# MoE weight stream and wide-expert matmuls: float32r hi/lo split for the 128-row experts, with resized weight, split and activation buffers

A Trainium2 kernel in Tile, reviewed for correctness before it was run.

## The reference

~~~python
import jax, jax.numpy as jnp
from jax import lax
import numpy as np
D_MODEL = 1024
BATCH = 1
SEQ = 256
DEPTH = 2
D_MIX = D_MODEL
N_ATTN_HEADS = 8
HEAD_DIM = 64
D_ATTN = N_ATTN_HEADS * HEAD_DIM
D_LRU = D_MIX - D_ATTN
N_LRU_BLOCKS = 8
LRU_BLOCK = D_LRU // N_LRU_BLOCKS
CONV_WIDTH = 4
LRU_C = 8.0
DILATED_PATTERNS = ((128, 1), (512, 4), (2048, 16))
N_BUCKETS = 32
MAX_DISTANCE = 2048
D_IN = 3 * D_ATTN + 2 * D_LRU
D_FF_DENSE = 2816
N_EXPERTS = 8
TOP_K = 2
D_FF_EXPERT = 3584
N_DENSE = (DEPTH + 1) // 2
N_MOE = DEPTH // 2
DEEPNORM_ALPHA = (2.0 * DEPTH) ** 0.25
DEEPNORM_BETA = (8.0 * DEPTH) ** -0.25
LN_EPS = 1e-5
RMS_EPS = 1e-6
NEG_INF = -1e30
kernel_name = 'hybrid_rglru_dilated_attn_moe'
f32 = jnp.float32
def _t5_bucket(dist):
    max_exact = N_BUCKETS // 2
    d = np.maximum(dist, 1).astype(np.float32)
    large = max_exact + (np.log(d / max_exact) / np.log(MAX_DISTANCE / max_exact)
                         * (N_BUCKETS - max_exact)).astype(np.int32)
    large = np.minimum(large, N_BUCKETS - 1)
    return np.where(dist < max_exact, dist, large).astype(np.int32)
def _dilated_window_attention(q, k, v, rel_bias, window, dilation):
    B, S, H, Dh = q.shape
    nk = window // dilation
    L = S // dilation
    nb = -(-L // nk)
    Lp = nb * nk
    def by_residue(t):
        t = t.reshape(B, L, dilation, H, Dh).transpose(0, 2, 1, 3, 4)
        return jnp.pad(t, ((0, 0), (0, 0), (0, Lp - L), (0, 0), (0, 0)))
    def kv_windows(t):
        t = jnp.pad(by_residue(t), ((0, 0), (0, 0), (nk, 0), (0, 0), (0, 0)))
        t = t.reshape(B, dilation, nb + 1, nk, H, Dh)
        return jnp.concatenate([t[:, :, :-1], t[:, :, 1:]], axis=3)
    qb = by_residue(q).reshape(B, dilation, nb, nk, H, Dh)
    kw = kv_windows(k)
    vw = kv_windows(v)
    qi = np.arange(nk)[:, None]
    kj = np.arange(2 * nk)[None, :]
    delta = qi + nk - kj
    band = (delta >= 0) & (delta <= nk)
    nonneg = (np.arange(nb)[:, None, None] > 0) | (kj >= nk)[None]
    valid = jnp.asarray(band[None] & nonneg)
    bucket = _t5_bucket(np.clip(delta, 0, nk) * dilation)
    bias = jnp.transpose(rel_bias.astype(f32)[bucket], (2, 0, 1))
    s = jnp.einsum('brnqhc,brnkhc->brnhqk', qb.astype(f32), kw.astype(f32)) * (HEAD_DIM ** -0.5) + bias
    s = jnp.where(valid[:, None], s, NEG_INF)
    lse = jax.nn.logsumexp(s, axis=-1)
    p = jnp.exp(s - lse[..., None])
    o = jnp.einsum('brnhqk,brnkhc->brnqhc', p.astype(v.dtype), vw)
    def back(t):
        t = jnp.swapaxes(t[:, :, :L], 1, 2)
        return t.reshape((B, S) + t.shape[3:])
    o = back(o.reshape(B, dilation, Lp, H, Dh))
    lse = back(jnp.swapaxes(lse, 3, 4).reshape(B, dilation, Lp, H))
    return o, lse
def _mixture_of_dilations(q, k, v, rel_bias):
    outs, lses = [], []
    for window, dilation in DILATED_PATTERNS:
        o, l = _dilated_window_attention(q, k, v, rel_bias, window, dilation)
        outs.append(o.astype(f32))
        lses.append(l)
    w = jax.nn.softmax(jnp.stack(lses), axis=0)
    return jnp.einsum('pbsh,pbshc->bshc', w, jnp.stack(outs))
def _rglru_branch(u, gate, conv_w, conv_b, w_a, b_a, w_x, b_x, lru_lambda):
    B, S, C = u.shape
    u = lax.conv_general_dilated(u, conv_w, window_strides=(1,), padding=[(CONV_WIDTH - 1, 0)],
                                 dimension_numbers=('NWC', 'WIO', 'NWC'),
                                 feature_group_count=C) + conv_b
    ub = u.reshape(B, S, N_LRU_BLOCKS, LRU_BLOCK)
    r = jax.nn.sigmoid(jnp.einsum('bsgi,gij->bsgj', ub, w_a).reshape(B, S, C) + b_a).astype(f32)
    i = jax.nn.sigmoid(jnp.einsum('bsgi,gij->bsgj', ub, w_x).reshape(B, S, C) + b_x).astype(f32)
    log_a = -LRU_C * r * jax.nn.softplus(-lru_lambda.astype(f32))
    a = jnp.exp(log_a)
    beta = jnp.sqrt(-jnp.expm1(2.0 * log_a)) * (i * u.astype(f32))
    def combine(left, right):
        a_l, b_l = left
        a_r, b_r = right
        return a_l * a_r, a_r * b_l + b_r
    _, h = lax.associative_scan(combine, (a, beta), axis=1)
    return jax.nn.gelu(gate.astype(f32)) * h
def _rms_norm(t, g):
    t = t.astype(f32)
    return t * lax.rsqrt(jnp.mean(t * t, axis=-1, keepdims=True) + RMS_EPS) * g.astype(f32)
def _layer_norm(t, g, b):
    tf = t.astype(f32)
    mu = jnp.mean(tf, axis=-1, keepdims=True)
    var = jnp.mean(jnp.square(tf - mu), axis=-1, keepdims=True)
    y = (tf - mu) * lax.rsqrt(var + LN_EPS) * g.astype(f32) + b.astype(f32)
    return y.astype(t.dtype)
def _hybrid_mixer(x, w_in, conv_w, conv_b, w_a, b_a, w_x, b_x, lru_lambda, rel_bias,
                  g_attn, g_lru, w_out):
    B, S, _ = x.shape
    p = jnp.einsum('bsd,de->bse', x, w_in)
    q, k, v, u, gate = jnp.split(p, [D_ATTN, 2 * D_ATTN, 3 * D_ATTN, 3 * D_ATTN + D_LRU], axis=-1)
    heads = lambda t: t.reshape(B, S, N_ATTN_HEADS, HEAD_DIM)
    attn = _mixture_of_dilations(heads(q), heads(k), heads(v), rel_bias).reshape(B, S, D_ATTN)
    lru = _rglru_branch(u, gate, conv_w, conv_b, w_a, b_a, w_x, b_x, lru_lambda)
    y = jnp.concatenate([_rms_norm(attn, g_attn), _rms_norm(lru, g_lru)], axis=-1).astype(x.dtype)
    return jnp.einsum('bsm,md->bsd', y, w_out)
def _swiglu(x, w_gate, w_up, w_down):
    h = jax.nn.silu(jnp.einsum('bsd,df->bsf', x, w_gate)) * jnp.einsum('bsd,df->bsf', x, w_up)
    return jnp.einsum('bsf,fd->bsd', h, w_down)
def _moe_swiglu(x, router_w, w_gate, w_up, w_down):
    logits = jnp.einsum('bsd,de->bse', x, router_w).astype(f32)
    top_val, top_idx = lax.top_k(logits, TOP_K)
    top_p = jax.nn.softmax(top_val, axis=-1)
    comb = jnp.sum(top_p[..., None] * jax.nn.one_hot(top_idx, N_EXPERTS, dtype=f32), axis=-2)
    y = jnp.zeros(x.shape, f32)
    for e in range(N_EXPERTS):
        y = y + comb[..., e:e + 1] * _swiglu(x, w_gate[e], w_up[e], w_down[e]).astype(f32)
    return y.astype(x.dtype)
def setup_inputs(seed: int = 0) -> dict:
    key = jax.random.key(seed)
    ks = jax.random.split(key, 24)
    nrm = lambda k, shape, scale: jax.random.normal(k, shape, f32) * scale
    a0 = jax.random.uniform(ks[9], (DEPTH, D_LRU), f32, minval=0.9, maxval=0.999)
    s0 = a0 ** (1.0 / LRU_C)
    return {
        'x': nrm(ks[0], (BATCH, SEQ, D_MODEL), 1.0),
        'w_in': nrm(ks[1], (DEPTH, D_MODEL, D_IN), D_MODEL ** -0.5),
        'conv_w': nrm(ks[2], (DEPTH, CONV_WIDTH, 1, D_LRU), CONV_WIDTH ** -0.5),
        'conv_b': nrm(ks[3], (DEPTH, D_LRU), 0.01),
        'w_a': nrm(ks[4], (DEPTH, N_LRU_BLOCKS, LRU_BLOCK, LRU_BLOCK), LRU_BLOCK ** -0.5),
        'b_a': nrm(ks[5], (DEPTH, D_LRU), 0.01),
        'w_x': nrm(ks[6], (DEPTH, N_LRU_BLOCKS, LRU_BLOCK, LRU_BLOCK), LRU_BLOCK ** -0.5),
        'b_x': nrm(ks[7], (DEPTH, D_LRU), 0.01),
        'lru_lambda': jnp.log(s0) - jnp.log1p(-s0),
        'rel_bias': nrm(ks[8], (N_BUCKETS, N_ATTN_HEADS), 0.5),
        'g_attn': 1.0 + nrm(ks[10], (DEPTH, D_ATTN), 0.02),
        'g_lru': 1.0 + nrm(ks[11], (DEPTH, D_LRU), 0.02),
        'w_out': nrm(ks[12], (DEPTH, D_MIX, D_MODEL), D_MIX ** -0.5 * DEEPNORM_BETA),
        'ln1_g': 1.0 + nrm(ks[13], (DEPTH, D_MODEL), 0.02),
        'ln1_b': nrm(ks[14], (DEPTH, D_MODEL), 0.01),
        'ln2_g': 1.0 + nrm(ks[15], (DEPTH, D_MODEL), 0.02),
        'ln2_b': nrm(ks[16], (DEPTH, D_MODEL), 0.01),
        'ffn_w_gate': nrm(ks[17], (N_DENSE, D_MODEL, D_FF_DENSE), D_MODEL ** -0.5),
        'ffn_w_up': nrm(ks[18], (N_DENSE, D_MODEL, D_FF_DENSE), D_MODEL ** -0.5),
        'ffn_w_down': nrm(ks[19], (N_DENSE, D_FF_DENSE, D_MODEL), D_FF_DENSE ** -0.5 * DEEPNORM_BETA),
        'router_w': nrm(ks[20], (N_MOE, D_MODEL, N_EXPERTS), D_MODEL ** -0.5),
        'moe_w_gate': nrm(ks[21], (N_MOE, N_EXPERTS, D_MODEL, D_FF_EXPERT), D_MODEL ** -0.5),
        'moe_w_up': nrm(ks[22], (N_MOE, N_EXPERTS, D_MODEL, D_FF_EXPERT), D_MODEL ** -0.5),
        'moe_w_down': nrm(ks[23], (N_MOE, N_EXPERTS, D_FF_EXPERT, D_MODEL), D_FF_EXPERT ** -0.5 * DEEPNORM_BETA),
    }
def reference(x, w_in, conv_w, conv_b, w_a, b_a, w_x, b_x, lru_lambda, rel_bias, g_attn, g_lru,
              w_out, ln1_g, ln1_b, ln2_g, ln2_b, ffn_w_gate, ffn_w_up, ffn_w_down, router_w,
              moe_w_gate, moe_w_up, moe_w_down):
    for layer in range(DEPTH):
        m = _hybrid_mixer(x, w_in[layer], conv_w[layer], conv_b[layer], w_a[layer], b_a[layer],
                          w_x[layer], b_x[layer], lru_lambda[layer], rel_bias,
                          g_attn[layer], g_lru[layer], w_out[layer])
        x = _layer_norm(DEEPNORM_ALPHA * x + m, ln1_g[layer], ln1_b[layer])
        if layer % 2 == 0:
            j = layer // 2
            f = _swiglu(x, ffn_w_gate[j], ffn_w_up[j], ffn_w_down[j])
        else:
            j = layer // 2
            f = _moe_swiglu(x, router_w[j], moe_w_gate[j], moe_w_up[j], moe_w_down[j])
        x = _layer_norm(DEEPNORM_ALPHA * x + f, ln2_g[layer], ln2_b[layer])
    return x
_drawn_inputs = setup_inputs
def setup_inputs(seed=0):
    import zlib
    import numpy as np
    out = dict(_drawn_inputs(seed))
    spreads = {}
    factors = {'b_a': 22.949, 'b_x': 8.0, 'g_attn': 6.386, 'g_lru': 11.953}
    for name, (base, spread) in spreads.items():
        noise = np.random.default_rng([zlib.crc32(name.encode()), seed]).standard_normal(out[name].shape)
        drawn = base * np.exp(spread * noise) if base else spread * noise
        out[name] = __import__('jax').numpy.asarray(drawn.astype(out[name].dtype))
    for name, factor in factors.items():
        out[name] = (out[name] * factor).astype(out[name].dtype)
    return out
~~~

## The kernel before

This version passed the check below.

Parts that the change does not touch are left out, as marked.

~~~python
import math
from contextlib import ExitStack
import concourse.bass as bass
import concourse.tile as tile
from concourse import mybir
from concourse.bass import ds
from concourse._compat import with_exitstack
F32 = mybir.dt.float32
F32R = mybir.dt.float32r
I32 = mybir.dt.int32
AF = mybir.ActivationFunctionType
ALU = mybir.AluOpType
AX = mybir.AxisListType
P = 128
D = 1024
S = 256
H = 8
DA = 512
DIN = 2560
FD = 2816
FE = 3584
E = 8
DEPTH = 2
ALPHA = (2.0 * DEPTH) ** 0.25
LN_EPS = 1e-5
RMS_EPS = 1e-6
GELU_C = math.sqrt(2.0 / math.pi)
KC = D // P
UNSEL = 1024.0
NHI = 4
SLOT = {"wb": 0, "uc": 1, "qT": 2, "kT": 3, "rg": 4, "ig": 5, "av": 6, "th": 7, "gt": 8, "tg": 9,
        "P10": 10, "P11": 0, "vt": 4, "Lh": 5, "Ll": 6, "PTa0": 7, "PTa1": 3, "O": 10, "Ah": 2, "Al": 1,
        "xT0": 6, "xT1": 7, "setup": 9, "xf0": 0, "xf1": 9}
NM2 = 3
SEQ = (None, 3, 0, 4, 1, 5, 2, 6)
CAP = (128, 64, 128, 64, 128, 64, 64, 64)
NW_BASE = 5
NW_EXTRA = 5
LOOK = 2
class WeightStream:
    def __init__(self, tc, pool, units):
        self.nc = tc.nc
        self.units = units
        self.loaded = 0
        self.n_hi = 0
        self.n_lo = 0
        self.taken = 0
        self.w = {}
        self.hl = {}
        self.owner = {}
        self.n_split = sum(u[3] for u in units)
        self.free = [(pool, f"w{j}") for j in range(NW_BASE)]
        self.ring = {p: [(pool, f"{p}{j}") for j in range(NHI)] for p in ("hi", "lo")}
        self.first = None
        self.after = {}
        self.lent = None
    def add(self, slots):
        self.free += slots
        self._fill()
    def lend(self, slot):
        self.lent = slot
        self.add([slot])
    def shrink(self, n):
        for _ in range(n):
            self.add([self.ring[kind].pop(0) for kind in ("hi", "lo")])
    def _tile(self, slot, i, kind, dt):
        k, n = self.units[i][1]
        return slot[0].tile([P, k, n], dt, name=f"{kind}{i}", tag=slot[1])
    def _split_tile(self, i, kind):
        slot = self.ring[kind].pop(0)
        self.ring[kind].append(slot)
        return self._tile(slot, i, kind, F32R)
    def _fill(self):
        while self.free and self.loaded < len(self.units):
            self._load()
    def _load(self):
        i = self.loaded
        src, dims, scale, split = self.units[i]
        if not split:
            src = src()
        self.owner[i] = self.free.pop(0)
        w = self._tile(self.owner[i], i, "w", F32)
        self.w[i] = w
        self.loaded += 1
        if i == 0:
            for j, (a, _) in enumerate(self._parts(i)):
                self.nc.sync.dma_start(w[a], src[a])
                self.first[0](j + 1)
        elif i in (1, len(self.units) - 2, len(self.units) - 1):
            for j, (a, _) in enumerate(self._parts(i)):
                self.nc.sync.dma_start(w[a], src[a] if i == 1 else src[:, :, j])
        else:
            self.nc.sync.dma_start(w, src)
        if i in self.after:
            self.after[i]()
    def _parts(self, i):
        _, (k, n), scale, _ = self.units[i]
        if scale is not None:
            return [((slice(None), slice(j, j + 1)), scale[j]) for j in range(2)]
        if i < 2 or i >= len(self.units) - 2:
            m = 4 if i == 0 else 2
            return [((slice(None), slice(j * k // m, (j + 1) * k // m)), None) for j in range(m)]
        return [((slice(None),), None)]
    def _hi(self):
        i = self.n_hi
        while self.loaded <= i:
            self._load()
        w = self.w[i]
        hi = self._split_tile(i, "hi")
        for a, sc in self._parts(i):
            if sc is None:
                self.nc.scalar.activation(hi[a], w[a], AF.Copy)
            else:
                self.nc.scalar.activation(hi[a], w[a], AF.Copy, scale=sc)
            if i == 0:
                self.first[1](0)
        self.hl[i] = [hi]
        self.n_hi += 1
    def _lo(self, engine=None):
        i = self.n_lo
        while self.n_hi <= i:
            self._hi()
        V = engine or self.nc.vector
        w = self.w.pop(i)
        hi = self.hl[i][0]
        lo = self._split_tile(i, "lo")
        for j, (a, sc) in enumerate(self._parts(i)):
            if sc is None:
                V.tensor_tensor(out=lo[a], in0=w[a], in1=hi[a].bitcast(F32), op=ALU.subtract)
            else:
                V.scalar_tensor_tensor(lo[a], w[a], sc, hi[a].bitcast(F32),
                                       op0=ALU.mult, op1=ALU.subtract)
            if i == 0:
                self.first[1](1)
        self.hl[i].append(lo)
        self.n_lo += 1
        self._freed(i)
    def _freed(self, i):
        slot = self.owner.pop(i)
        if slot == self.lent:
            self.lent = None
        else:
            self.add([slot])
    def raw(self):
        i = self.taken
        while self.loaded <= i:
            self._load()
        self.taken += 1
        return i, self.w.pop(i)
    def done(self, *ids):
        for i in ids:
            self._freed(i)
    def ahead_hi(self, n=LOOK):
        while self.n_hi < min(self.n_split, self.taken + n):
            self._hi()
    def ahead(self, n=LOOK):
        while self.n_lo < min(self.n_split, self.taken + n):
            self._lo()
    def next(self, look=LOOK):
        i = self.taken
        while self.n_lo <= i:
            self._lo()
        self.taken += 1
        self.ahead(look)
        return self.hl.pop(i)
@with_exitstack
def trunk(ctx, tc, x, xT, w_in, w_out, prm, wbd, rb, ohc, cst, ln1_g, ln1_b, ln2_g, ln2_b,
          ffn_w_gate, ffn_w_up, ffn_w_down, router_w, moe_w_gate, moe_w_up, moe_w_down, out):
    nc = tc.nc
    V, A, T, G = nc.vector, nc.scalar, nc.tensor, nc.gpsimd
    base = ctx.enter_context(tc.tile_pool(name="base", bufs=1))
    ps = ctx.enter_context(tc.tile_pool(name="ps", bufs=1, space=bass.MemoryType.PSUM))
    dram = ctx.enter_context(tc.tile_pool(name="dram", bufs=1, space=bass.MemoryType.DRAM))
    ctx.enter_context(tc.manual_schedule())
    cnt = [0]
    def sm(shape=None):
        cnt[0] += 1
        t = ps.tile([P, 512], F32, name=f"sm{cnt[0]}", tag="sm", bufs=4)
# ... lines 179 to 182 left out
    def banks():
        if bank_pool[0] is not None:
            bank_pool[0].close()
        cnt[0] += 1
        bank_pool[0] = ExitStack()
        bank_pool[1] = bank_pool[0].enter_context(
            tc.tile_pool(name=f"banks{cnt[0]}", bufs=1, space=bass.MemoryType.PSUM, reuse_waits="tile"))
    def halves():
        cnt[0] += 1
        return [bank_pool[1].tile([P, 512], F32, name=f"acc{cnt[0]}_{i}", tag="acc", bufs=4) for i in range(2)]
    def big(shape=None):
        cnt[0] += 1
        t = bank_pool[1].tile([P, 1024], F32, name=f"big{cnt[0]}", tag="big", bufs=2)
        if shape:
            t = t.rearrange("p (a b) -> p a b", a=shape)
        return t
    def mm(o, l, r, first, last):
        T.matmul(o, l, r, start=first, stop=last)
    units = []
    TS = [slice(0, P), slice(P, S)]
    HS = [slice(0, 512), slice(512, 1024)]
# ... lines 204 to 206 left out
    def ln_col(L, which, gb, k):
        j = L * 72 + 40 + which * 16 + gb * 8 + k
        return prms[:, j:j + 1]
    def unit(src, k, scale=None):
        units.append((src.rearrange("p (k n) -> p k n", k=k), (k, 2048 // k), scale, True))
    def mixer_units(L):
        for i in range(10):
            unit(w_in[L, i], 8 if i < 8 else 4)
        for i, c in enumerate((4, 6, 0, 2)):
            unit(w_out[L, i], 2, [prm_col(L, 8 + (c + j) // 4, (c + j) % 4) for j in range(2)])
    NB = FE // 512
    blocks = [(e, b) for e in range(E) for b in range(NB)]
    expert_id = {0: 0}
    def expert_of(s):
        if s not in expert_id:
            expert_id[s] = nc.values_load(
                idi[0:1, s - 1:s], engines=[mybir.EngineType.SP], min_val=1, max_val=E - 1,
                skip_runtime_bounds_check_because="the ranks of experts 1 to 7 are a permutation of 0 to 6")
        return expert_id[s]
    def moe_unit(w, s, b, half, k):
        def src():
            e = expert_of(s)
            if s == 0:
                return w[e, b, half].rearrange("p (k n) -> p k n", k=k)
            return w[ds(e, 1), b, half].rearrange("o p (k n) -> p (o k) n", k=k)
        units.append((src, (k, 2048 // k), None, False))
    def all_units():
        mixer_units(0)
        for fp in range(FD // 256):
            unit(ffn_w_gate[fp], 8)
            unit(ffn_w_up[fp], 8)
            if fp > 0:
                unit(ffn_w_down[fp - 1], 2)
        unit(ffn_w_down[FD // 256 - 1], 2)
        mixer_units(1)
# ... lines 242 to 248 left out
        for hf in range(2):
            def src(hf=hf):
                w = moe_w_down[ds(expert_of(E - 1), 1), NB - 1]
                return w.rearrange("o u p (j d) -> p (o u) j d", j=2)[:, :, :, HS[hf]]
            units.append((src, (4, 512), None, False))
    wpool = ctx.enter_context(tc.tile_pool(name="wpool", bufs=1))
    lnp = ctx.enter_context(tc.tile_pool(name="lnp", bufs=1))
    rt = ctx.enter_context(tc.tile_pool(name="rt", bufs=1))
    mx_stack = ExitStack()
    lnq = mx_stack.enter_context(tc.tile_pool(name="lnq", bufs=1))
    mpool = mx_stack.enter_context(tc.tile_pool(name="mpool", bufs=1))
    prms = lnq.tile([P, 144], F32, name="prms")
    all_units()
    U = WeightStream(tc, wpool, units)
    mxp = ctx.enter_context(tc.tile_pool(name="mxp", bufs=1, side="right"))
    xh = mxp.tile([P, KC, S], F32R, name="xh", tag="xh")
    xl = mxp.tile([P, KC, S], F32R, name="xl", tag="xl")
    ax = mxp.tile([P, 2, D], F32, name="ax", tag="ax")
    csts = base.tile([P, 384], F32, name="csts")
# ... lines 268 to 270 left out
    setup = mpool.tile([P, 1024], F32, name="setup", tag=f"m4_{SLOT['setup']}")
# ... lines 272 to 275 left out
    trir = base.tile([P, P], F32R, name="trir")
    onesr = base.tile([P, P], F32R, name="onesr")
    ones = base.tile([P, 2], F32, name="ones")
    mhalf = base.tile([P, 1], F32, name="mhalf")
# ... lines 280 to 282 left out
    bias_t = mxp.tile([P, H, S], F32, name="bias_t", tag="bias_t")
    rw = lnq.tile([P, KC, E], F32, name="rw")
    def row_bcast(v):
        return bass.AP(tensor=v.tensor, offset=v.offset, ap=[[0, P], [1, D]])
    def ln_params(g, b, L):
        tg = lnq.tile([P, D], F32, name=f"lng{cnt[0]}", tag="lng")
        tb = lnq.tile([P, D], F32, name=f"lnb{cnt[0]}", tag="lnb")
# ... lines 290 to 296 left out
    class LayerNorm:
        def __init__(self, r, gb, o):
            self.r, self.gb, self.o = r, gb, o
            self.st = lnp.tile([P, 2, 6], F32, name=f"st{cnt[0]}", tag="st", bufs=2)
            self.mv = lnp.tile([P, 2], F32, name=f"mv{cnt[0]}", tag="mv", bufs=2)
            cnt[0] += 1
        def stats(self, hf):
            V.bn_stats(self.st[:, hf, :], self.r[:, HS[hf]])
        def apply(self):
            r, mv = self.r, self.mv
            V.bn_aggr(mv, self.st)
            rsqrt(mv[:, 1:2], mv[:, 1:2], LN_EPS, 1.0)
            for n in HS:
                V.scalar_tensor_tensor(r[:, n], r[:, n], mv[:, 0:1], self.gb[0][:, n],
                                       op0=ALU.subtract, op1=ALU.mult)
            for n in HS:
                V.scalar_tensor_tensor(self.o[:, n], r[:, n], mv[:, 1:2], self.gb[1][:, n],
                                       op0=ALU.mult, op1=ALU.add)
# ... lines 315 to 325 left out
    xt = [rt.tile([P, D], F32, name=f"xt{t}") for t in range(2)]
    nsp8 = base.tile([P, 2, 4], F32, name="nsp8")
    for i in range(max(SLOT.values()) + 1):
        mpool.tile([P, 1024], F32, name=f"m4_{i}", tag=f"m4_{i}")
    xTs = [mpool.tile([P, 4, S], F32, name=f"xT{j}", tag=f"m4_{SLOT[f'xT{j}']}") for j in range(2)]
    ev = base.tile([P, 2, 4], F32, name="ev")
    zv = base.tile([P, 2, 4], F32, name="zv")
    z2 = base.tile([P, 2, 4], F32, name="z2")
    sr = base.tile([P, 2, 4], F32, name="sr")
# ... lines 335 to 340 left out
    def x_split(part):
        j = xs[part]
        xs[part] += 1
        if j < 4:
            a = slice(j * 2, j * 2 + 2)
            if part == 0:
                A.activation(xh[:, a, :], x_part(j), AF.Copy)
            else:
                V.tensor_tensor(out=xl[:, a, :], in0=x_part(j), in1=xh[:, a, :].bitcast(F32), op=ALU.subtract)
    warm = onesr[:, None, :].to_broadcast([P, 4, P])
    def keep_warm(n, p):
# ... lines 352 to 357 left out
    def small_loads():
        nc.sync.dma_start(csts, cst[:, 0:384])
        nc.sync.dma_start(tri, cst[:, 384:512])
        nc.sync.dma_start(rw, router_w[0].rearrange("(k p) e -> p k e", p=P))
    U.first = (x_load, x_split)
    U.after = {2: bias_loads, 3: small_loads}
    keep_warm(9, sm())
    x_load(0)
    x_split(0)
    x_split(1)
    U.ahead()
    def softplus():
        lam = prms.rearrange("p (l n) -> p l n", l=2)[:, :, 28:32]
        G.tensor_scalar(ev, lam, -1.0, 0.0, op0=ALU.mult, op1=ALU.max)
        G.tensor_scalar(zv, lam, 1.0, 0.0, op0=ALU.mult, op1=ALU.max)
        G.tensor_tensor(out=ev, in0=ev, in1=zv, op=ALU.add)
# ... lines 374 to 387 left out
    rwg = lnq.tile([P, KC, E], F32, name="rwg")
    rwb = lnq.tile([P, E], F32, name="rwb")
    setup2 = mpool.tile([P, 1024], F32, name="setup2", tag=f"m4_{SLOT['P10']}")
# ... lines 391 to 402 left out
    def bias_setup():
# ... lines 404 to 407 left out
        vd = dram.tile([H, 384], F32, name="vd")
        vr = dram.tile([P, H, 384], F32, name="vr")
# ... lines 410 to 430 left out
    def first_projects(prev):
# ... lines 432 to 448 left out
        return res
    def transpose_pair(src):
        p = sm(2)
        for c in range(2):
            for t in range(2):
                T.transpose(p[:, c, TS[t]], src(t, c), ident)
        return p
    def down_mm(acc, first, last, lh, ll, wh, wl):
        for hf in range(2):
            mm(acc[hf], lh, wh[:, HS[hf]], first, False)
# ... lines 459 to 461 left out
    def mixer(L, pool, prev):
        def mt(shape, name, dt=F32):
            if name in SLOT:
                return pool.tile(shape, dt, name=f"{name}_{L}", tag=f"m4_{SLOT[name]}")
            m2 = math.prod(shape[1:]) == 512
            if m2:
                return pool.tile(shape, dt, name=f"{name}_{L}", tag="m2", bufs=NM2)
            return lnp.tile(shape, dt, name=f"{name}_{L}", tag=name)
# ... lines 470 to 551 left out
        Z = mt([P, 2, H], "Z")
# ... lines 553 to 653 left out
        O = mt([P, 2, H, 64], "O")
# ... lines 655 to 706 left out
    def dense(pool, prev):
        nfp = FD // 256
        n_split = [0]
        def split(src):
            hhl = pool.tile([P, 2, 2, S], F32R, name=f"hhl{cnt[0]}", tag=f"m4_{4 + n_split[0] % 4}")
# ... lines 712 to 716 left out
        def glu(pg, pu):
            sg = pool.tile([P, 2, S], F32, name=f"sg{cnt[0]}", tag="m2", bufs=NM2)
# ... lines 719 to 729 left out
        sg = pool.tile([P, 2, S], F32, name="sgx", tag="m2", bufs=NM2)
# ... lines 731 to 733 left out
        for fp in range(1, nfp):
            pg = project()
            if fp == 1:
                hprev = split(transpose_pair(lambda t, c: sg[:, t, c * P:(c + 1) * P]))
            pu = project()
            if fp == nfp - 1:
                U.ahead(3)
            hcur = glu(pg, pu)
            if fp < nfp - 1:
                w = U.next()
                for t in range(2):
                    down(fp - 1, t, w, hprev)
            hprev, hold = hcur, hprev
        U._lo(G)
        w = [U.next(1), U.next(0)]
        hh = [hold, hprev]
        def part(t, hf, i):
            n = HS[hf]
            h, (wh, wl) = hh[i], w[i]
            m = []
            for c in range(2):
                m.append((acc[t][hf], h[:, 0, c, TS[t]], wh[:, c, n], False, False))
                m.append((acc[t][hf], h[:, 0, c, TS[t]], wl[:, c, n], False, False))
            for c in range(2):
                m.append((acc[t][hf], h[:, 1, c, TS[t]], wh[:, c, n], False, i == 1 and c == 1))
            return m
        def mms(t, hf):
            if t == 0:
                return (part(0, 0, 0) + part(0, 1, 0) if hf == 0 else []) + part(0, hf, 1)
            return part(t, hf, 0) + part(t, hf, 1)
        def add(t, hf, aside=False):
            n = HS[hf]
            if aside:
                q = pool.tile([P, 512], F32, name="aside", tag="m2", bufs=NM2)
                A.activation(q, acc[t][hf], AF.Copy)
                G.tensor_tensor(out=ax[:, t, n], in0=ax[:, t, n], in1=q, op=ALU.add)
            else:
                V.tensor_tensor(out=ax[:, t, n], in0=ax[:, t, n], in1=acc[t][hf], op=ALU.add)
        return mms, add, gb
    moe_stack = ExitStack()
    ring_stack = ExitStack()
    def x_emit(t, later=None):
        def emit(a, p):
            h = xh[:, a, TS[t]]
            A.activation(h, p, AF.Copy)
            def low():
                V.tensor_tensor(out=xl[:, a, TS[t]], in0=p, in1=h.bitcast(F32), op=ALU.subtract)
            if later is None:
                low()
            else:
                later.append(low)
        return emit
    def scaled(t):
        G.tensor_scalar(ax[:, t, :], xt[t], ALPHA, None, op0=ALU.mult)
    def boundary(f):
# ... lines 789 to 799 left out
        run(mms(1, 1), {8: lambda: transpose_x(xt[0], 0, x_emit(0)),
                        11: lambda: transpose_x(xt[0], 1, x_emit(0, later))})
        U.ahead_hi(3)
        scaled(0)
        add(1, 1)
# ... lines 805 to 807 left out
        def rest():
            U.ahead(2)
            scaled(1)
        return [lambda: transpose_x(xt[1], 0, x_emit(1)), lambda: transpose_x(xt[1], 1, x_emit(1)), rest]
# ... lines 812 to 814 left out
    xf = [mpool.tile([P, 4, S], F32, name=f"xf{q}", tag=f"m4_{SLOT[f'xf{q}']}") for q in range(2)]
    def xf_emit(t):
        def emit(a, p):
            A.activation(xf[a.start // 4][:, :, TS[t]], p, AF.Copy)
        return emit
    mms, add, gb = f
    ln = [LayerNorm(ax[:, t, :], gb, xt[t]) for t in range(2)]
    def center(t):
        mv = ln[t].mv
        V.bn_aggr(mv, ln[t].st)
        V.tensor_scalar(ax[:, t, HS[0]], ax[:, t, HS[0]], mv[:, 0:1], None, op0=ALU.subtract)
        rsqrt(mv[:, 1:2], mv[:, 1:2], LN_EPS, 1.0)
        V.tensor_scalar(ax[:, t, HS[1]], ax[:, t, HS[1]], mv[:, 0:1], None, op0=ALU.subtract)
    def normalise(t):
        for n in HS:
            V.scalar_tensor_tensor(xt[t][:, n], ax[:, t, n], ln[t].mv[:, 1:2], gb[0][:, n],
                                   op0=ALU.mult, op1=ALU.mult)
            G.tensor_tensor(out=xt[t][:, n], in0=xt[t][:, n], in1=gb[1][:, n], op=ALU.add)
    lg = rt.tile([P, 2, E], F32, name="lg")
    cmp = lnq.tile([P, 2, E, 2, E], F32, name="cmp")
    rank = rt.tile([P, 2, E], F32, name="rank")
    sel = rt.tile([P, 2, E], F32R, name="sel")
    def logits(t):
        p = sm()
        for k in range(KC):
            mm(p[:, 0:E], xf[k // 4][:, k % 4, TS[t]], rwg[:, k, :], k == 0, k == KC - 1)
        return p
    def select(t, p):
# ... lines 843 to 865 left out
    plg = logits(0)
    keep_warm(1, big())
    for q in range(2):
        transpose_x(ax[:, 1, :], q, xf_emit(1))
    keep_warm(2, big())
    normalise(1)
    select(0, plg)
    select(1, logits(1))
    keep_warm(7, big())
    U.shrink(NHI)
    mx_stack.close()
    banks()
    ep = moe_stack.enter_context(tc.tile_pool(name="ep", bufs=1, reuse_waits="tile"))
    U.add([(ring_stack.enter_context(tc.tile_pool(name=f"wx{j}", bufs=1, side="right", reuse_waits="tile")), "w")
           for j in range(NW_EXTRA)])
    U.lend((mxp, "ax"))
    pr = rt.tile([P, 2, E], F32, name="pr")
    pos = rt.tile([P, 2, E], F32, name="pos")
    mxl = rt.tile([P, 2], F32, name="mxl")
    zs = rt.tile([P, 2], F32, name="zs")
    nmean = rt.tile([P, 2], F32, name="nmean")
    cntf = rt.tile([P, 1], F32, name="cntf")
    cnti = rt.tile([1, 1], I32, name="cnti")
    cnt8 = ep.tile([P, E], F32, name="cnt8")
    cap8 = ep.tile([P, E], F32, name="cap8")
    rank7 = ep.tile([P, E - 1], F32, name="rank7")
    cmp7 = ep.tile([P, E - 1, 2, E - 1], F32, name="cmp7")
    perm = ep.tile([P, E - 1, E - 1], F32, name="perm")
    tmp7 = ep.tile([P, E - 1, E - 1], F32, name="tmp7")
    id7 = ep.tile([P, E - 1], F32, name="id7")
    posq = ep.tile([P, 2, E], F32, name="posq")
    prq = ep.tile([P, 2, E], F32, name="prq")
    idi = ep.tile([1, E - 1], I32, name="idi")
# ... lines 899 to 904 left out
    def one_hot(pool, posc, name, T=P, bufs=1):
        oh = pool.tile([P, 2, P // T, T], F32, name=name, tag="oh", bufs=bufs)
# ... lines 907 to 910 left out
    def gather(oh, dst, T=P):
        n = 512 // T
        for q in range(KC // n):
            p = sm()[:, 0:n * T].rearrange("p (a b) -> p a b", a=n)
            for j in range(n):
# ... lines 916 to 919 left out
    def transposed_one_hot(pool, oh, name):
        p = sm()
        for t in range(2):
            T.transpose(p[:, t * P:(t + 1) * P], oh[:, t].rearrange("p c n -> p (c n)"), ident)
        oht = pool.tile([P, 2, P], F32R, name=name, tag="oht")
        V.tensor_copy(oht, p[:, 0:2 * P].rearrange("p (t n) -> p t n", t=2))
        return oht
    def y_split(pool, a, name, tags=("y0", "y1")):
        if tags is None:
            y = pool.tile([P, 2, 512], F32R, name=name, tag="g", bufs=2)
            y = [y[:, i, :] for i in range(2)]
        else:
            y = [pool.tile([P, 512], F32R, name=f"{name}{i}", tag=tags[i]) for i in range(2)]
        A.activation(y[0], a, AF.Copy)
        V.tensor_tensor(out=y[1], in0=a, in1=y[0].bitcast(F32), op=ALU.subtract)
        return y
    def combine(oht, y, hf, prc):
        for t in range(2):
            p = sm()
            mm(p, oht[:, t, :], y[0], True, False)
            mm(p, oht[:, t, :], y[1], False, True)
            V.scalar_tensor_tensor(ax[:, t, HS[hf]], p, prc(t), ax[:, t, HS[hf]], op0=ALU.mult, op1=ALU.add)
    st = {}
    ohe = {}
    def expert_one_hot(s):
        ohe[s] = one_hot(ep, lambda t: (pos if s == 0 else posq)[:, t, s:s + 1], f"oh{s}", CAP[s], 2)
    def start_expert(s):
        g = ep.tile([P, KC, CAP[s]], F32, name=f"g{s}", tag="g", bufs=2)
        def dst(a, p):
            A.activation(g[:, a, :], p, AF.Copy)
        gather(ohe[s], dst, CAP[s])
        st[s] = g
    def moe_project(s, g, between=None):
        T_ = CAP[s]
        C = P // T_
        n = 512 // C
        p = sm()[:, 0:n]
        for kh in range(2):
            i, w = U.raw()
            if kh == 1 and between is not None:
                between()
            for k in range(4):
                kk = kh * 4 + k
                for c in range(C):
                    mm(p[c * T_:(c + 1) * T_, :], g[:, kk, :], w[:, k, c * n:(c + 1) * n], kk == 0, kk == KC - 1)
            U.done(i)
        return p
    acc = {}
    def transpose_block(s, b, h):
        nj = 4 * CAP[s] // P
        p = sm(4)
        for j in range(nj):
            T.transpose(p[:, j, :], h[:, j * P:(j + 1) * P], ident)
        ht = ep.tile([P, nj, P], F32, name=f"ht{s}_{b}", tag="ht")
        A.activation(ht, p[:, 0:nj, :], AF.Copy)
        return ht
    def down_block(s, b, ht):
        if b == 0:
            acc[s] = halves()
        a = acc[s]
        T_ = CAP[s]
        C = P // T_
        i0, w0 = U.raw()
        if C == 1:
            for u in range(2):
                i, w = (i0, w0) if u == 0 else U.raw()
                for j in range(2):
                    c = u * 2 + j
                    for hf in range(2):
                        mm(a[hf], ht[:, c, :], w[:, j, HS[hf]], b == 0 and c == 0, b == NB - 1 and c == 3)
                U.done(i)
            return
        i1, w1 = U.raw()
        for j in range(2):
            for hf in range(2):
                for c, w in enumerate((w0, w1)):
                    r = slice(c * T_, (c + 1) * T_)
                    mm(a[hf][r], ht[:, j, r], w[:, j, HS[hf]], b == 0 and j == 0, b == NB - 1 and j == 1)
        U.done(i0, i1)
    def finish_expert(s):
        oht = transposed_one_hot(ep, ohe[s], f"oht{s}")
        for hf in range(2):
            y = y_split(ep, acc[s][hf], f"y{s}_{hf}_")
            yield
            combine(oht, y, hf, lambda t: prq[:, t, s:s + 1])
    expert_one_hot(0)
    V.tensor_reduce(out=mxl, in_=lg, op=ALU.max, axis=AX.X, negate=True)
    for t in range(2):
        A.activation(pr[:, t, :], lg[:, t, :], AF.Exp, bias=mxl[:, t:t + 1])
    A.activation(zs, mxl, AF.Silu)
    start_expert(0)
    def route_weights():
        pc = sm()
        for t in range(2):
            mm(pc[:, 0:E], onesr, sel[:, t, :], t == 0, t == 1)
        V.tensor_copy(cnt8, pc[:, 0:E])
# ... lines 1016 to 1031 left out
        V.tensor_tensor(out=pr, in0=pr, in1=zs[:, :, None].to_broadcast([P, 2, E]), op=ALU.mult)
        for src, dst in ((pos, posq), (pr, prq)):
            V.tensor_copy(dst[:, :, 0:1], src[:, :, 0:1])
            for t in range(2):
                V.tensor_tensor(out=tmp7, in0=perm, in1=src[:, t, None, 1:E].to_broadcast([P, n, n]), op=ALU.mult)
                V.tensor_reduce(out=dst[:, t, 1:E], in_=tmp7, op=ALU.add, axis=AX.X)
        V.memset(cap8[:, 0:1], float(CAP[0]))
        V.tensor_scalar(cap8[:, 1:E], perm[:, 0, :], float(CAP[1]), None, op0=ALU.mult)
        for s in range(2, E):
            V.scalar_tensor_tensor(cap8[:, 1:E], perm[:, s - 1, :], float(CAP[s]), cap8[:, 1:E],
                                   op0=ALU.mult, op1=ALU.add)
        V.tensor_tensor(out=cnt8, in0=cnt8, in1=cap8, op=ALU.subtract)
        V.tensor_reduce(out=cntf, in_=cnt8, op=ALU.max, axis=AX.X)
        V.tensor_scalar(cnti, cntf[0:1, 0:1], 0.0, None, op0=ALU.max)
    pend = None
    for s, b in blocks:
        g = st[s]
        hts = []
        pg = moe_project(s, g, None if pend is None else lambda: hts.append(transpose_block(*pend)))
        n = 512 * CAP[s] // P
        h = ep.tile([P, n], F32, name=f"h{s}_{b}", tag="h")
        A.activation(h, pg, AF.Silu)
        if (s, b) == (0, 0):
            route_weights()
        if s == 1 and b == 0:
            assert U.lent is None
            ax = mxp.tile([P, 2, D], F32, name="axm", tag="ax")
            for t in range(2):
                scaled(t)
        if b == 1 and s > 0:
            next(fin)
        pu = moe_project(s, g)
        V.tensor_tensor(out=h, in0=h, in1=pu, op=ALU.mult)
        if b == NB - 1 and s + 1 < E:
            start_expert(s + 1)
        if pend is not None:
            down_block(*pend[0:2], hts[0])
            if b == 1 and s > 0:
                next(fin, None)
            if b == 0:
                fin = finish_expert(s - 1)
                next(fin)
        if b == 2 and s + 1 < E:
            expert_one_hot(s + 1)
        if (s, b) == (E - 1, 3):
            oht_last = transposed_one_hot(ep, ohe[E - 1], f"oht{E - 1}")
        pend = (s, b, h)
    gbt = wpool.tile([P, 2, D], F32, name="gb2", tag=next(tag for pool, tag in U.free if pool is wpool))
    nc.sync.dma_start(gbt[:, 0, :], row_bcast(ln2_g[1]))
    nc.sync.dma_start(gbt[:, 1, :], row_bcast(ln2_b[1]))
    ht = transpose_block(*pend)
    def last_down(hf, w, js):
        for j in js:
            for c in range(2):
                r = slice(c * 64, c * 64 + 64)
                mm(acc[E - 1][hf][r], ht[:, j, r], w[:, 2 * j + c, :], False, j == 1)
    def last_split(hf):
        return y_split(ep, acc[E - 1][hf], f"y{E - 1}_{hf}_", (("y0", "y1"), None)[hf])
    def last_combine(hf, y):
        combine(oht_last, y, hf, lambda t: prq[:, t, E - 1:E])
    last_down(0, U.raw()[1], range(2))
    y = last_split(0)
    w = U.raw()[1]
    last_down(1, w, range(1))
    last_combine(0, y)
# ... lines 1097 to 1099 left out
    with tc.If(mc > 0):
        V.tensor_tensor(out=pos, in0=pos, in1=cap8[:, None, :].to_broadcast([P, 2, E]), op=ALU.subtract)
        with tc.For_i(0, E, 1) as e:
            oacc = halves()
            for rnd in range(2):
                with tc.tile_pool(name=f"ov{rnd}", bufs=1) as ov, tc.tile_pool(name=f"ow{rnd}", bufs=2) as ow:
                    pc = ov.tile([P, 2], F32, name=f"pc{rnd}")
                    wc = ov.tile([P, 2], F32, name=f"wc{rnd}")
                    for src, dst in ((pos, pc), (pr, wc)):
                        V.tensor_copy(dst[:, :, None], src[:, :, ds(e, 1)])
                    if rnd:
                        V.tensor_scalar(pc, pc, -float(P), None, op0=ALU.add)
                    oh = one_hot(ov, lambda t: pc[:, t:t + 1], f"oho{rnd}")
                    gx = ov.tile([P, KC, P], F32, name=f"gx{rnd}")
                    def dst(a, p):
                        A.activation(gx[:, a, :], p, AF.Copy)
                    gather(oh, dst)
                    for b in range(NB):
                        pgu = []
                        for w in (moe_w_gate, moe_w_up):
                            p = sm()
                            for kh in range(2):
                                wt = ow.tile([P, 4, 512], F32, name=f"wo{cnt[0]}", tag="wo")
                                nc.sync.dma_start(wt, w[ds(e, 1), b, kh].rearrange("o p (k f) -> p (o k) f", k=4))
                                for k in range(4):
                                    kk = kh * 4 + k
                                    mm(p, gx[:, kk, :], wt[:, k, :], kk == 0, kk == KC - 1)
                            pgu.append(p)
                        h = ov.tile([P, 512], F32, name=f"ho{rnd}_{b}", tag="ho")
                        A.activation(h, pgu[0], AF.Silu)
# ... lines 1130 to 1133 left out
                        hT = ov.tile([P, 4, P], F32, name=f"hT{rnd}_{b}", tag="hT")
                        A.activation(hT, p, AF.Copy)
                        for u in range(2):
                            wt = ow.tile([P, 2, D], F32, name=f"wd{rnd}_{b}_{u}", tag="wo")
                            nc.sync.dma_start(wt, moe_w_down[ds(e, 1), b, u].rearrange("o p (k d) -> p (o k) d", k=2))
                            for j in range(2):
                                c = u * 2 + j
                                for hf in range(2):
                                    mm(oacc[hf], hT[:, c, :], wt[:, j, hf * 512:(hf + 1) * 512],
                                       b == 0 and c == 0, b == NB - 1 and c == 3)
                    oht = transposed_one_hot(ov, oh, f"ohto{rnd}")
                    for hf in range(2):
# ... lines 1146 to 1151 left out
    for t in range(2):
# ... lines 1153 to 1156 left out
        rsqrt(mv[:, 1:2], mv[:, 1:2], LN_EPS, 1.0)
        for n in HS:
            A.activation(xt[t][:, n], ax[:, t, n], AF.Identity, bias=nmean[:, t:t + 1])
    for t in range(2):
        for n in HS:
            V.scalar_tensor_tensor(ax[:, t, n], xt[t][:, n], ln[t].mv[:, 1:2], gbt[:, 0, n],
                                   op0=ALU.mult, op1=ALU.mult)
# ... lines 1164 to 1167 left out
_NAMES = ["x", "xT", "w_in", "w_out", "prm", "wbd", "rb", "ohc", "cst", "ln1_g", "ln1_b", "ln2_g", "ln2_b",
          "ffn_w_gate", "ffn_w_up", "ffn_w_down", "router_w", "moe_w_gate", "moe_w_up", "moe_w_down"]
def _layout(i):
# ... lines 1171 to 1186 left out
    for n in ("ffn_w_gate", "ffn_w_up"):
        r[n] = np.ascontiguousarray(a[n][0].reshape(KC, P, -1, 256).transpose(2, 1, 0, 3)).reshape(-1, P, 2048)
    r["ffn_w_down"] = np.ascontiguousarray(a["ffn_w_down"][0].reshape(-1, 2, P, D).transpose(0, 2, 1, 3)) \
        .reshape(-1, P, 2048)
# ... lines 1191 to 1193 left out
    r["moe_w_down"] = np.ascontiguousarray(a["moe_w_down"][0].reshape(E, -1, 2, 2, P, D).transpose(0, 1, 2, 4, 3, 5)) \
        .reshape(E, -1, 2, P, 2048)
    r["xT"] = np.ascontiguousarray(x.T.reshape(KC, P, S).transpose(1, 0, 2))
    def cols(v):
        return v.reshape(-1, 4, P).transpose(2, 0, 1).reshape(P, -1)
    prm = []
    for L in range(DEPTH):
        prm.append(cols(np.concatenate([a["conv_w"][L, :, 0], a["conv_b"][L][None], a["b_a"][L][None],
                                        a["b_x"][L][None], a["lru_lambda"][L][None], a["g_attn"][L][None],
                                        a["g_lru"][L][None]])))
        prm += [a[n][L].reshape(KC, P).T for n in ("ln1_g", "ln1_b", "ln2_g", "ln2_b")]
    r["prm"] = np.ascontiguousarray(np.concatenate(prm, axis=1))
    wbd = np.zeros((DEPTH, P, 2, 4, P), f)
# ... lines 1207 to 1230 left out
    cst[:, 256:384] = np.tile((np.arange(8)[None] < np.arange(8)[:, None]).reshape(1, 64), 2)
    r["cst"] = cst
    return r
def kernel(**inputs):
# ... lines 1235 to 1240 left out
    for name in _NAMES:
        v = data[name]
        arrays[f"in_{name}_dram"] = v
        args.append(nc.dram_tensor(f"in_{name}_dram", v.shape, mybir.dt.from_np(v.dtype), kind="ExternalInput").ap())
    args.append(nc.dram_tensor("out_0_dram", (S, D), F32, kind="ExternalOutput").ap())
# ... lines 1246 to 1250 left out
~~~

## The change

The experts with a capacity of 128 rows move from plain fp32 matmuls to the three-product float32r scheme that the mixer and dense layers already use. Their gathered activations, transposed hidden blocks and weights are each split into a rounded high part and a residual low part. The weight stream learns to interleave split and raw units, so that splitting runs ahead across expert boundaries. Part of the split rings stays alive through the MoE phase, and one extra weight slot is given up to pay for the larger activation buffers.

~~~diff
--- before.py
+++ after.py
@@ -34,9 +34,9 @@
 NM2 = 3
 SEQ = (None, 3, 0, 4, 1, 5, 2, 6)
 CAP = (128, 64, 128, 64, 128, 64, 64, 64)
 NW_BASE = 5
-NW_EXTRA = 5
+NW_EXTRA = 4
 LOOK = 2
 class WeightStream:
     def __init__(self, tc, pool, units):
         self.nc = tc.nc
@@ -47,9 +47,8 @@
         self.taken = 0
         self.w = {}
         self.hl = {}
         self.owner = {}
-        self.n_split = sum(u[3] for u in units)
         self.free = [(pool, f"w{j}") for j in range(NW_BASE)]
         self.ring = {p: [(pool, f"{p}{j}") for j in range(NHI)] for p in ("hi", "lo")}
         self.first = None
         self.after = {}
@@ -59,11 +58,10 @@
         self._fill()
     def lend(self, slot):
         self.lent = slot
         self.add([slot])
-    def shrink(self, n):
-        for _ in range(n):
-            self.add([self.ring[kind].pop(0) for kind in ("hi", "lo")])
+    def shrink(self, hi, lo):
+        self.add([self.ring[kind].pop(0) for kind, n in (("hi", hi), ("lo", lo)) for _ in range(n)])
     def _tile(self, slot, i, kind, dt):
         k, n = self.units[i][1]
         return slot[0].tile([P, k, n], dt, name=f"{kind}{i}", tag=slot[1])
     def _split_tile(self, i, kind):
@@ -75,9 +73,9 @@
             self._load()
     def _load(self):
         i = self.loaded
         src, dims, scale, split = self.units[i]
-        if not split:
+        if callable(src):
             src = src()
         self.owner[i] = self.free.pop(0)
         w = self._tile(self.owner[i], i, "w", F32)
         self.w[i] = w
@@ -145,22 +143,31 @@
         i = self.taken
         while self.loaded <= i:
             self._load()
         self.taken += 1
+        self.ahead()
         return i, self.w.pop(i)
     def done(self, *ids):
         for i in ids:
             self._freed(i)
+    def _is_raw(self, i):
+        return not self.units[i][3]
     def ahead_hi(self, n=LOOK):
-        while self.n_hi < min(self.n_split, self.taken + n):
-            self._hi()
+        while self.n_hi < min(len(self.units), self.taken + n):
+            if self._is_raw(self.n_hi):
+                self.n_hi += 1
+            else:
+                self._hi()
     def ahead(self, n=LOOK):
-        while self.n_lo < min(self.n_split, self.taken + n):
-            self._lo()
+        while self.n_lo < min(len(self.units), self.taken + n):
+            if self._is_raw(self.n_lo):
+                self.n_lo += 1
+                self.n_hi = max(self.n_hi, self.n_lo)
+            else:
+                self._lo()
     def next(self, look=LOOK):
+        self.ahead(1)
         i = self.taken
-        while self.n_lo <= i:
-            self._lo()
         self.taken += 1
         self.ahead(look)
         return self.hl.pop(i)
 @with_exitstack
@@ -228,9 +235,9 @@
             e = expert_of(s)
             if s == 0:
                 return w[e, b, half].rearrange("p (k n) -> p k n", k=k)
             return w[ds(e, 1), b, half].rearrange("o p (k n) -> p (o k) n", k=k)
-        units.append((src, (k, 2048 // k), None, False))
+        units.append((src, (k, 2048 // k), None, CAP[s] == P))
     def all_units():
         mixer_units(0)
         for fp in range(FD // 256):
             unit(ffn_w_gate[fp], 8)
@@ -871,9 +878,10 @@
     normalise(1)
     select(0, plg)
     select(1, logits(1))
     keep_warm(7, big())
-    U.shrink(NHI)
+    U.shrink(NHI - 3, NHI - 2)
+    U.ahead_hi(3)
     mx_stack.close()
     banks()
     ep = moe_stack.enter_context(tc.tile_pool(name="ep", bufs=1, reuse_waits="tile"))
     U.add([(ring_stack.enter_context(tc.tile_pool(name=f"wx{j}", bufs=1, side="right", reuse_waits="tile")), "w")
@@ -925,9 +933,9 @@
         V.tensor_copy(oht, p[:, 0:2 * P].rearrange("p (t n) -> p t n", t=2))
         return oht
     def y_split(pool, a, name, tags=("y0", "y1")):
         if tags is None:
-            y = pool.tile([P, 2, 512], F32R, name=name, tag="g", bufs=2)
+            y = pool.tile([P, 2, 512], F32R, name=name, tag="g", bufs=3)
             y = [y[:, i, :] for i in range(2)]
         else:
             y = [pool.tile([P, 512], F32R, name=f"{name}{i}", tag=tags[i]) for i in range(2)]
         A.activation(y[0], a, AF.Copy)
@@ -943,67 +951,86 @@
     ohe = {}
     def expert_one_hot(s):
         ohe[s] = one_hot(ep, lambda t: (pos if s == 0 else posq)[:, t, s:s + 1], f"oh{s}", CAP[s], 2)
     def start_expert(s):
-        g = ep.tile([P, KC, CAP[s]], F32, name=f"g{s}", tag="g", bufs=2)
+        wide = CAP[s] == P
+        g = [ep.tile([P, KC, CAP[s]], F32R if wide else F32, name=f"g{s}_{i}", tag="g", bufs=3)
+             for i in range(1 + wide)]
         def dst(a, p):
-            A.activation(g[:, a, :], p, AF.Copy)
+            A.activation(g[0][:, a, :], p, AF.Copy)
+            if wide:
+                V.tensor_tensor(out=g[1][:, a, :], in0=p, in1=g[0][:, a, :].bitcast(F32), op=ALU.subtract)
         gather(ohe[s], dst, CAP[s])
         st[s] = g
     def moe_project(s, g, between=None):
         T_ = CAP[s]
         C = P // T_
         n = 512 // C
         p = sm()[:, 0:n]
         for kh in range(2):
-            i, w = U.raw()
+            if C == 1:
+                wh, wl = U.next()
+            else:
+                i, w = U.raw()
             if kh == 1 and between is not None:
                 between()
             for k in range(4):
                 kk = kh * 4 + k
+                if C == 1:
+                    mm(p, g[0][:, kk, :], wh[:, k, :], kk == 0, False)
+                    mm(p, g[0][:, kk, :], wl[:, k, :], False, False)
+                    mm(p, g[1][:, kk, :], wh[:, k, :], False, kk == KC - 1)
+                    continue
                 for c in range(C):
-                    mm(p[c * T_:(c + 1) * T_, :], g[:, kk, :], w[:, k, c * n:(c + 1) * n], kk == 0, kk == KC - 1)
-            U.done(i)
+                    mm(p[c * T_:(c + 1) * T_, :], g[0][:, kk, :], w[:, k, c * n:(c + 1) * n], kk == 0, kk == KC - 1)
+            if C > 1:
+                U.done(i)
         return p
     acc = {}
     def transpose_block(s, b, h):
         nj = 4 * CAP[s] // P
+        wide = CAP[s] == P
         p = sm(4)
         for j in range(nj):
             T.transpose(p[:, j, :], h[:, j * P:(j + 1) * P], ident)
-        ht = ep.tile([P, nj, P], F32, name=f"ht{s}_{b}", tag="ht")
-        A.activation(ht, p[:, 0:nj, :], AF.Copy)
+        ht = [ep.tile([P, nj, P], F32R if wide else F32, name=f"ht{s}_{b}_{i}", tag=f"ht{i}") for i in range(1 + wide)]
+        A.activation(ht[0], p[:, 0:nj, :], AF.Copy)
+        if wide:
+            V.tensor_tensor(out=ht[1], in0=p, in1=ht[0].bitcast(F32), op=ALU.subtract)
         return ht
     def down_block(s, b, ht):
         if b == 0:
             acc[s] = halves()
         a = acc[s]
         T_ = CAP[s]
         C = P // T_
-        i0, w0 = U.raw()
         if C == 1:
             for u in range(2):
-                i, w = (i0, w0) if u == 0 else U.raw()
+                wh, wl = U.next()
                 for j in range(2):
                     c = u * 2 + j
+                    first, last = b == 0 and c == 0, b == NB - 1 and c == 3
                     for hf in range(2):
-                        mm(a[hf], ht[:, c, :], w[:, j, HS[hf]], b == 0 and c == 0, b == NB - 1 and c == 3)
-                U.done(i)
+                        mm(a[hf], ht[0][:, c, :], wh[:, j, HS[hf]], first, False)
+                        mm(a[hf], ht[0][:, c, :], wl[:, j, HS[hf]], False, False)
+                    for hf in range(2):
+                        mm(a[hf], ht[1][:, c, :], wh[:, j, HS[hf]], False, last)
             return
-        i1, w1 = U.raw()
+        (i0, w0), (i1, w1) = U.raw(), U.raw()
         for j in range(2):
             for hf in range(2):
                 for c, w in enumerate((w0, w1)):
                     r = slice(c * T_, (c + 1) * T_)
-                    mm(a[hf][r], ht[:, j, r], w[:, j, HS[hf]], b == 0 and j == 0, b == NB - 1 and j == 1)
+                    mm(a[hf][r], ht[0][:, j, r], w[:, j, HS[hf]], b == 0 and j == 0, b == NB - 1 and j == 1)
         U.done(i0, i1)
     def finish_expert(s):
         oht = transposed_one_hot(ep, ohe[s], f"oht{s}")
         for hf in range(2):
             y = y_split(ep, acc[s][hf], f"y{s}_{hf}_")
             yield
             combine(oht, y, hf, lambda t: prq[:, t, s:s + 1])
     expert_one_hot(0)
+    U.ahead(3)
     V.tensor_reduce(out=mxl, in_=lg, op=ALU.max, axis=AX.X, negate=True)
     for t in range(2):
         A.activation(pr[:, t, :], lg[:, t, :], AF.Exp, bias=mxl[:, t:t + 1])
     A.activation(zs, mxl, AF.Silu)
@@ -1078,9 +1105,9 @@
         pend = (s, b, h)
     gbt = wpool.tile([P, 2, D], F32, name="gb2", tag=next(tag for pool, tag in U.free if pool is wpool))
     nc.sync.dma_start(gbt[:, 0, :], row_bcast(ln2_g[1]))
     nc.sync.dma_start(gbt[:, 1, :], row_bcast(ln2_b[1]))
-    ht = transpose_block(*pend)
+    ht = transpose_block(*pend)[0]
     def last_down(hf, w, js):
         for j in js:
             for c in range(2):
                 r = slice(c * 64, c * 64 + 64)
~~~

## The check

The check is the build for the chip, then a run in the instruction-level simulator with its race detector on. The run must end, and the outputs must be finite and agree with the reference within bounds. The ways it can end:

A. it passes
B. a data race: two accesses to the same memory (SBUF, PSUM or DRAM) that nothing orders, a PSUM bank conflict among them
C. a semaphore race: a wait that different increments can meet, or an increment or clear that is not ordered with a wait and can change what the wait sees
D. deadlock or hang: instructions wait on each other for ever, whether the build finds the cycle, the simulator stops, or the run times out
E. NaN or inf turns up in an output or on the way
F. wrong values: finite, but they differ from the reference by more than the check allows
G. a read of memory that was never written or still holds another tile's data, or an access out of bounds
H. the build refuses the kernel: no space, an operand or instruction that the hardware rules do not allow, or a check of the builder such as low-precision accumulation
I. the chip stops the program with an error

## The review, before the run

**Low-part ring (highest risk).** `NHI` is 4, and `U.shrink(NHI - 3, NHI - 2)` takes one `hi` slot and two `lo` slots away. Three `hi` and two `lo` slots remain, each under its own tag with one buffer.

The demand is larger than two. The mixers and the dense layer have 14 + 33 + 14 = 61 units, so `taken` is 61 when the MoE starts. Units 61, 62 and 63 are gate and up weights of expert 0, whose `CAP` is 128, so they are split units. The new `U.ahead(3)` after `expert_one_hot(0)` runs `_lo` until `n_lo` is 64. That leaves three low tiles live before any MoE matmul. However many were made before the shrink, up to two, popping the oldest ring entries makes lo63 take the slot of lo61.

lo61 is last read by `mm(p, g[0][:, kk, :], wl[:, k, :], False, False)` in the first `moe_project`. The subtraction that writes lo63 must therefore wait for those matmuls.

VectorE then owes more work behind that subtraction: `tensor_reduce` into `mxl`, then the low half of the gather, `V.tensor_tensor(out=g[1][:, a, :], ...)`, in `start_expert(0)`. TensorE's order for unit 61 is `g[0]·wh`, `g[0]·wl`, `g[1]·wh` at k = 0, then k = 1. The third product needs `g[1]`. The remaining `wl` reads at k = 1 to 3 stand behind it.

The cycle is: lo63 waits for the release of lo61; that waits for TensorE past k = 0; that waits for `g[1]`; that stands behind lo63 on VectorE. The kernel runs under `tc.manual_schedule()`, so the written order should hold. The Trainium skill's page "PSUM — Partial Sum Buffer" says VectorE's queue is strict FIFO and matmuls start and complete in program order, so the hardware offers no escape.

**Steady state.** `next()` increments `taken` and calls `ahead(2)` before the caller's matmuls. Units i, i+1 and i+2 are then live, again three against two. Here lo(i+2) waits only for matmuls whose other inputs come earlier on VectorE, so per-engine order could survive. A scheduler that follows global program order would not. Earlier phases had four slots; the visible dense tail peaks at four live low tiles.

**High-part ring.** Three live tiles fit three slots. hi(i+2) takes the slot of hi(i-1), whose matmuls are already written. Safe.

**Raw and split bookkeeping.** `ahead` skips raw units and keeps `n_hi >= n_lo`, so `_lo` never calls `_hi` on a raw unit. `callable(src)` replaces `not split`, which the split MoE units need. The callers of `raw()` in `moe_project` and `down_block` call `done` after their matmuls, and split units free their slot in `_lo`. Safe.

**Prefetch depth.** There are 5 + 3 + 4 slots plus the lent one, so 13. Expert 1 starts at unit 101, and loads reach it well after `route_weights()` has written `idi`. The lent `ax` slot is freed during expert 0, before `assert U.lent is None`.

**Activation buffers.** Tag `g` has three 4 KiB slots; wide plus narrow needs 2 + 1, and wide experts never adjoin. `ht0` and `ht1` are rewritten only after the previous `down_block`. SBUF changes by +4 +2 −8 KiB per partition, so space is no worse.

**PSUM.** In `down_block`, each half has its own bank; the start flag is set only on the first high product at b = 0, c = 0, and stop only on the last `ht[1]` product. `moe_project` follows the same rule. ScalarE and VectorE read the same bank, but the low subtraction depends on the ScalarE result. No collision.

**Numerics and dtypes.** hi·hi + hi·lo + lo·hi is already accepted in the dense layer. Each product pairs float32r with float32r. Narrow experts stay fp32, and `transpose_block(*pend)[0]` matches the new list return.

The place that deserves least trust is `U.ahead(3)` over a two-slot `lo` ring, ahead of `start_expert(0)`. It should show as a slot deadlock at build. It passes only if VectorE work is reordered around the blocked subtraction.

A 0.13, B 0.02, C 0.01, D 0.73, E 0.01, F 0.02, G 0.04, H 0.03, I 0.01

Forecast: D

## The result

The version deadlocked.

~~~text
DeadlockException: Deadlock detected!
Tile lo63_3922 (needed by I-3923, InstTensorTensor from kernel.py::127) is waiting for a slot of tag 'lo1' of pool 'wpool' (bufs=1); all of that tag's slots are held by lo61_3610.
Tile axm_4846 (needed by I-4847, InstTensorScalarPtr from kernel.py::794) is waiting for a slot of tag 'ax' of pool 'mxp' (bufs=1); all of that tag's slots are held by w77_3887.
Tile w79_3924 (needed by I-3925, InstDMACopy from kernel.py::91) is waiting for a slot of tag 'xh' of pool 'mxp' (bufs=1); all of that tag's slots are held by w63_3491.
If the tiles on a line above must be live at the same time, raise bufs= for their tag or give some of them another tag.
  line 1273, in kernel: with tile.TileContext(nc) as tc:
~~~

## The repair

A later version passed the same check. Against the failing version:

~~~diff
--- before.py
+++ after.py
@@ -873,19 +873,19 @@
     plg = logits(0)
     keep_warm(1, big())
     for q in range(2):
         transpose_x(ax[:, 1, :], q, xf_emit(1))
     keep_warm(2, big())
     normalise(1)
     select(0, plg)
     select(1, logits(1))
     keep_warm(7, big())
-    U.shrink(NHI - 3, NHI - 2)
+    U.shrink(NHI - 3, NHI - 3)
     U.ahead_hi(3)
     mx_stack.close()
     banks()
     ep = moe_stack.enter_context(tc.tile_pool(name="ep", bufs=1, reuse_waits="tile"))
     U.add([(ring_stack.enter_context(tc.tile_pool(name=f"wx{j}", bufs=1, side="right", reuse_waits="tile")), "w")
            for j in range(NW_EXTRA)])
     U.lend((mxp, "ax"))
     pr = rt.tile([P, 2, E], F32, name="pr")
     pos = rt.tile([P, 2, E], F32, name="pos")
~~~

## Why

**The lines.** `U.shrink(NHI - 3, NHI - 2)` with `NHI = 4` removes one `hi` slot and two `lo` slots. Three high slots and two low slots remain, each tag with one buffer. Later, just after `expert_one_hot(0)`, the new `U.ahead(3)` asks for three low tiles at once.

**The numbers.** The units before the experts are 14 + 33 + 14 = 61, so `taken` is 61 and `ahead(3)` fills until `n_lo` is 64. lo61, lo62 and lo63 must then all exist before any expert matmul.

Before the shrink the ring rotates over four slots, so lo61 falls in `lo1` (61 mod 4). The message confirms this. Whether lo62 was made before or after the shrink, the two remaining slots hand `lo1` to lo63. The message says that too: lo63 waits for `lo1`, which lo61 holds.

**Code order.** lo61, the holder, is written first. lo63, the waiter, comes next, at `U.ahead(3)`. The readers that would release lo61 come last: `mm(p, g[0][:, kk, :], wl[:, k, :], False, False)` for k = 0 to 3, in the first `moe_project`.

**The cycle.**
1. The VectorE subtraction that writes lo63 waits for lo61's slot.
2. Behind it in VectorE's order stand the reduction into `mxl` and, in `start_expert(0)`, the subtractions that write `g[1]`.
3. TensorE's third product at k = 0 reads `g[1]`. The reads of lo61 at k = 1 to 3 stand behind that product.
4. So lo61 is released only after VectorE passes lo63, and lo63 starts only after lo61 is released.

`tc.manual_schedule()` is consistent with the written order being kept on each engine.

**The other two lines of the message** follow from the first.
- w63 is read by the lo63 subtraction. `_lo` frees w63's slot right after that, and `_fill` loads w79 into it. w79 therefore waits behind lo63.
- w77 sits in the lent `ax` slot and is a split unit of expert 0, whose first 40 units are 61 to 100. Its split is written before `axm`, which is first written by `scaled(t)` at expert 1. That split cannot run while VectorE is stuck.

**The repair.** One line changes, to `U.shrink(NHI - 3, NHI - 3)`, which keeps three low slots. lo61, lo62 and lo63 then have a slot each. The lo63 subtraction no longer depends on expert matmuls, so the cycle is gone.

This is a cure: the ring now holds as many tiles as the code keeps live. Three is also the peak inside `next()`. It raises `taken` and calls `ahead(2)` before the caller's matmuls, so units i, i+1 and i+2 are live together.

The price is one weight slot fewer for prefetch. The rest of the change (`NW_EXTRA`, the `g` and `ht` buffers, the raw/split bookkeeping, the three-product matmuls) is the same in the failing version and in the later one that passed, so none of it needed changing.

**Not settled.** The evidence does not show whether two low slots would have sufficed without `U.ahead(3)`. In the steady state lo(i+2) would also reuse lo(i)'s slot ahead of its readers, though the other inputs of those matmuls come earlier on VectorE. Dropping or shortening that call instead of adding a slot is not run.

## On a chip

The exception comes up at `with tile.TileContext(nc) as tc:` while the kernel is being built, so no program reaches a chip. A program with the same waits and per-engine order would hang there: the Trainium skill's page "PSUM — Partial Sum Buffer" says VectorE's queue is strict FIFO and matmuls start and complete in program order. This rests on that page and the code; it was not run.

## The review in hindsight

The review was right, and the tool's first line names the tiles it predicted. The deciding step was to set the number of low tiles asked for by `U.ahead(3)` against the slots left by the shrink: "That leaves three low tiles live before any MoE matmul", and "lo63 take the slot of lo61".

It did not stop at the shortage, since a short ring alone may only stall. It followed VectorE's order from the blocked subtraction to `g[1]`, and TensorE's order from `g[1]` back to the remaining reads of lo61, which closes the cycle.

It left the two-slot steady state open, and the runs leave it open as well. Its total of 13 weight slots omits the `xh` slot that the message shows in use as a weight slot. No line that adds that slot is printed, and the forecast did not depend on the total.

## What to carry to other kernels

When a change shrinks a ring of buffers and also adds a call that fills the ring ahead of use, count the tiles live at that call and compare the count with the slots left, for each ring separately. If the call asks for more than there are, find the last reader of the oldest tile. If that reader needs work queued behind the blocked write on the same engine, and that order is kept, the result is a deadlock and not just a stall. In a message with several waiting tiles, look for the one whose holder is read only later in the code: here the other two lines followed from it.
